# Two-layer mixing block: three sequence branches, memory attention, product-key experts

A Trainium2 kernel in raw Bass, and a series of changes to it. Each change is traced through the code, then its result is given.

The kernel runs two layers as `Fori(0, DEPTH)` loops on the engines, ordered by hand-written semaphores. SP streams weights in groups of four slots through `ring`; ACT writes the high part `w_hi`, Pool or DVE the remainder `w_lo`, and PE multiplies with three partial products. In the expert part, PE turns the selection into PSUM banks 0 and 1, DVE builds the one-hot buffers `one1` and `one2`, and PE spreads them into banks 6 and 7, from which ACT copies the gates and stores them in DRAM. Woven between these batches, PE makes `up` tiles in banks 4 and 5 and ACT applies Gelu into `actv`. DVE then multiplies activations with reloaded gates, PE accumulates the `down` products in banks 0 to 3, and the result is turned back through banks 4 to 7.

## The inputs

The reference program's inputs, by name, type and shape:

~~~text
x: float32 [1, 256, 1024]
mem: float32 [1, 256, 1024]
positions: int32 [1, 256]
ln_mix: float32 [2, 1024]
w_in: float32 [2, 1024, 7936]
lb_param: float32 [2, 512]
hgrn_norm: float32 [2, 512]
swa_sinks: float32 [2, 8]
w_br_hgrn: float32 [2, 512, 1024]
w_br_ret: float32 [2, 512, 1024]
w_br_swa: float32 [2, 512, 1024]
w_out: float32 [2, 1024, 1024]
ln_xq: float32 [2, 1024]
ln_xkv: float32 [2, 1024]
w_xq: float32 [2, 1024, 1024]
w_xk: float32 [2, 1024, 1024]
w_xv: float32 [2, 1024, 1024]
w_xo: float32 [2, 1024, 1024]
ln_ffn: float32 [2, 1024]
peer_wq: float32 [2, 1024, 2048]
peer_keys: float32 [2, 2, 8, 128, 128]
peer_u: float32 [2, 16384, 1024]
peer_v: float32 [2, 16384, 1024]
ln_final: float32 [1024]
~~~

## The kernel

This version passes the check below. Parts that the changes do not touch are left out, as marked.

~~~python
from contextlib import ExitStack
import numpy as np
import concourse.bass as bass
from concourse import mybir
ALU = mybir.AluOpType
ACT = mybir.ActivationFunctionType
AX = mybir.AxisListType
F32 = mybir.dt.float32
F32R = mybir.dt.float32r
BF16 = mybir.dt.bfloat16
I32 = mybir.dt.int32
U32 = mybir.dt.uint32
P = 128
D = 1024
KC = D // P
T = 256
NT = T // P
DEPTH = 2
EPS = 1e-6
TINY = 1e-30
NEG_BIG = -1e30
HEADS = 4
SWA_DIM = 64
N_MEM = 256
XH = 4
PH = 8
TOPK = 16
NK = 128
SLOTS = 4
AHEAD = 96
BATCH = 4
CHUNK = 16
CHUNKS = T // CHUNK
BATCHES = T // BATCH
GB = 8
PURE = 9
MIXED = 2
ALONE = PURE * SLOTS + 2
WOVEN = 20
TURN = 2 * AHEAD - NK
G_RQ, G_RK, G_RV, G_RG, G_SQ, G_SKV, G_HF, G_HQ, G_HI, G_HG = range(10)
G_GATE = 10
G_BR0, G_LATE, G_BR1, G_BR2 = 15, 16, 17, 18
G_BR = (G_BR0, G_BR1, G_BR2)
G_OUT, G_XK, G_XQ, G_XV, G_XO = 19, 21, 23, 25, 27
G_WQ = 29
G_AHEAD = 33
G_MAIN = G_AHEAD + AHEAD // SLOTS
N_MAIN = (NK - AHEAD) // 2
G_TAIL = G_MAIN + N_MAIN
N_TAIL = AHEAD // SLOTS
GROUPS = G_TAIL + N_TAIL
T_RQ, T_RV, T_RG, T_SQ, T_SKV, T_HF, T_HQ, T_HI, T_HG, T_GATE = 0, 8, 12, 16, 20, 24, 28, 32, 36, 40
T_LATE = 64
T_BR = (60, 68, 72)
T_OUT, T_XK, T_XQ, T_XV, T_XO, T_WQ, TILES = 76, 84, 92, 100, 108, 116, 132
P_RV, P_SV, P_HI, P_XV, PAIRS = 0, 2, 3, 5, 9
SQUARES = KC + KC + KC // 2
GATES_OF = (0, KC, 2 * KC)
LEVELS = (0, 1, 2, 4, 8, 16, 32, 64, 128)
CHAIN = 146
def lay_constants():
# ... lines 63 to 67 left out
    freq = np.stack([np.tile(ret, 2), np.tile(swa, 4)], 1)
    def rotation(dim):
        r = np.zeros((P, P), f)
        for p in range(P):
            half = (p % dim) < dim // 2
            r[p + dim // 2 if half else p - dim // 2, p] = -1.0 if half else 1.0
        return r
# ... lines 75 to 95 left out
def build(nc, a):
    ctx = ExitStack()
    with ctx:
        def sb(name, shape, dt=F32):
            return ctx.enter_context(nc.sbuf_tensor(name, shape, dt))
        sems = {}
        def sem(name):
            if name not in sems:
                sems[name] = ctx.enter_context(nc.semaphore(name))
            return sems[name]
# ... lines 106 to 110 left out
        with nc.sbuf_tensor("o_r", [P, 6144], F32R) as o_r:
# ... lines 112 to 123 left out
        sink = small[:, 36:44]
        lower_all = sb("lower_all", [P, DEPTH, HEADS])
        low = sb("low", [P, HEADS])
        oml = sb("oml", [P, HEADS])
        gfin = sb("gfin", [P, KC])
        eps_pair = sb("eps", [P, 2])
        eps, spare = eps_pair[:, 0:1], eps_pair[:, 1:2]
        rinv = sb("rinv", [P, T])
        minv = sb("minv", [P, N_MEM])
        negm = sb("negm", [P, 8])
        mx = sb("mx", [P, 8])
        rsum = sb("rsum", [P, 8])
        esink = sb("esink", [P, 8])
        arena = sb("arena", [P, 27392])
        def part(at, *shape, dt=F32, of=arena):
            n = int(np.prod(shape)) // (2 if dt is BF16 else 1)
            v = of[:, at:at + n]
            if of is arena and dt is not F32:
                v = v.bitcast(dt)
            if len(shape) == 1:
                return v
            names = "abcd"[:len(shape)]
            return v.rearrange(f"p ({' '.join(names)}) -> p {' '.join(names)}",
                               **{k: n for k, n in zip(names, shape)})
        rq = part(0, HEADS, T)
        rk = part(1024, HEADS, T)
# ... lines 150 to 198 left out
        candw = part(18688, PH, TOPK * TOPK)
        hot = part(20736, P, TOPK, dt=BF16)
        cidx = part(21760, PH, TOPK, dt=U32)
        cij = part(21888, 2, P, dt=U32)
        cijb = part(22144, 2, P, dt=BF16)
        cbest = part(22272, NT, PH, TOPK)
        gsum = part(22528, NT, PH)
        work = part(22784, NT, SLOTS, NK)
        best = part(23808, NT, PH, 2, TOPK)
        idx = part(24320, NT, PH, 2, TOPK, dt=U32)
        idxb = part(24832, NT, PH, 2, TOPK, dt=BF16)
        sel = part(22784, NT, 3, P)
        col2 = part(26624, T)
        one1 = part(24576, 2, BATCH, P)
        one2 = part(25600, 2, BATCH, P)
        stage = part(1024, 2, NK, CHUNK, of=o_f)
        gate_tiles = part(1024, 2, CHUNKS, GB, CHUNK, of=o_f)
        y_rows = part(0, NT, D)
        product = part(24576, T)
        lbp = part(P, DEPTH, HEADS)
        branch_r = [part(0, 3, HEADS, T, of=o_r), part(3072, 3, HEADS, T, of=o_r)]
        mn_r = [part(0, KC, N_MEM, of=o_r), part(2048, KC, N_MEM, of=o_r)]
        xo_r = mn_r
        hr = [h_r[:, 0], h_r[:, 1]]
        gated_r = [part(0, 2, T, of=o_r), part(512, 2, T, of=o_r)]
        bank = ctx.enter_context(nc.psum_tensor("banks", [P, 8, 512], F32))
        four = bank[:, 0:4, :]
        w_sel = bank[:, 2:4, 0:P]
        mixed_2 = part(1024, 2, T)
        mixed = [mixed_2 if s == 2 else bank[:, s, :].rearrange("p (c t) -> p c t", c=2) for s in range(SLOTS)]
        def pview(b, banks, pattern, **k):
            return bank[:, b:b + banks, :].rearrange("p b n -> p (b n)").rearrange(pattern, **k)
        def tile_out(n):
            return bank[:, 4 + n % 2, 0:T]
        def batches_of(q):
            n = BATCHES // MIXED
            return range(min(n, q * n // (WOVEN - 2)), min(n, (q + 1) * n // (WOVEN - 2)))
        def bc(ap, axis, n):
            s = list(ap.shape)
            s.insert(axis, n)
            return ap.unsqueeze(axis).to_broadcast(s)
        def loaded(eng, g, s):
            eng.wait_ge(sem(f"slot{s}_loaded"), (g + 1) * 16)
        def used(eng, g, s):
            eng.wait_ge(sem(f"slot{s}_used"), g + 2)
        block = ctx.enter_context(nc.Block())
        @block.sync
        def _(sp):
            sp.dma_start(lbp, a["lb"]).then_inc(sem("lb_loaded"), 16)
            for k in range(0, KC, 2):
                sp.dma_start(x[:, k:k + 2, :], a["x"][:, k:k + 2, :]).then_inc(sem(f"x{k}_loaded"), 16)
            for dst, src in ((smalls[:, :, :], a["small"]), (freq[:, :], a["c_freq"]), (ident[:, :], a["c_ident"]),
                             (iota_f[:, :], a["c_iota"]), (gfin[:, :], a["gfin"])):
                sp.dma_start(dst, src).then_inc(sem("consts"), 16)
            def load(g, s):
                sp.dma_start(ring[:, s, :], a["stream"][bass.ds(g * SLOTS + s, 1)].rearrange("a p n -> (a p) n")
                             ).then_inc(sem(f"slot{s}_loaded"), 16)
            for s in range(SLOTS):
                load(0, s)
            def refill(g, s):
                sp.wait_ge(sem(f"low{s}"), g)
                load(g, s)
            with sp.Fori(0, DEPTH) as l:
                def gate_tile(j, parity):
                    sp.wait_ge(sem("multiplied"), l * NK + j * GB - GB)
                    sp.dma_start(gate_tiles[:, parity], a["gates"][:, :, bass.ds(j * GB, GB), :].rearrange("c p b t -> p c b t")
                                 ).then_inc(sem(f"gate{parity}_loaded"), 16)
                def refills(g, slots=range(SLOTS)):
                    for s in slots:
                        refill(l * GROUPS + g, s)
                with sp.Fori(1, G_MAIN + 1) as g:
                    refills(g)
                for parity in range(2):
                    sp.wait_ge(sem(f"gates_kept{parity}"), l * 128 + 144)
                sp.dma_start(gate_tiles[:, 0], a["gates"][:, :, 0:GB, :].rearrange("c p b t -> p c b t")
                             ).then_inc(sem("gate0_loaded"), 16)
                refills(G_MAIN + 1)
                sp.dma_start(gate_tiles[:, 1], a["gates"][:, :, GB:2 * GB, :].rearrange("c p b t -> p c b t")
                             ).then_inc(sem("gate1_loaded"), 16)
                with sp.Fori(0, N_MAIN // 8 - 1) as i:
                    for r in range(2):
                        for k in range(4):
                            refills(G_MAIN + 2 + 4 * r + k + i * 8)
                        gate_tile(i * 2 + 2 + r, r)
                for k in range(6, 2, -1):
                    refills(G_TAIL - k)
                gate_tile(N_MAIN // 4, 0)
                for k in range(2, -1, -1):
                    refills(G_TAIL - k)
                with sp.Fori(0, N_TAIL // 4 - 1) as i:
                    for r in range(2):
                        refills(G_TAIL + 1 + r * 2 + i * 4, (0, 1))
                        gate_tile(N_MAIN // 4 + 1 + r + i * 2, 1 - r)
                        refills(G_TAIL + 1 + r * 2 + i * 4, (2, 3))
                        refills(G_TAIL + 2 + r * 2 + i * 4)
                refills(GROUPS - 3, (0, 1))
                gate_tile(NK // GB - 1, 1)
                refills(GROUPS - 3, (2, 3))
                refills(GROUPS - 2)
                refills(GROUPS - 1)
                refills(GROUPS)
            for k in range(0, KC, 2):
                sp.wait_ge(sem("final"), k + 2)
                sp.dma_start(a["out"][:, k:k + 2, :], h[:, k:k + 2, :]).then_inc(sem("stored"), 16)
            for s in range(1, SLOTS):
                sp.wait_ge(sem(f"slot{s}_loaded"), (DEPTH * GROUPS + 1) * 16)
            sp.wait_ge(sem("stored"), KC // 2 * 16)
        N_CONST = 5 * 16
        @block.gpsimd
        def _(pool):
            def low_part(g, s):
                pool.wait_ge(sem(f"high{s}"), g + 1)
                pool.tensor_tensor(w_lo[:, s, :], ring[:, s, :], w_hi[:, s, :], ALU.subtract
                                   ).then_inc(sem(f"low{s}"), 1)
            low_part(0, 0)
            with pool.Fori(0, DEPTH) as l:
                for s in range(1, SLOTS):
                    low_part(l * GROUPS, s)
                with pool.Fori(1, G_MAIN) as g:
                    for s in range(SLOTS):
                        low_part(l * GROUPS + g, s)
                low_part(l * GROUPS + GROUPS, 0)
        @block.tensor
        def _(pe):
            pe.wait_ge(sem("setup_dve"), 1)
            pe.sem_inc(sem("spread"), 2)
            for s in range(SLOTS):
                pe.sem_inc(sem(f"slot{s}_used"), 1)
            def rms_sums(src, chunks, ready, at, out):
                pe.wait_ge(ready, at)
                for k in range(chunks):
                    m = pe.matmul(out, ones[:, :], src[:, k, :], start=(k == 0), stop=(k == chunks - 1))
                return m
            def rms_pairs(at, b=6):
                for k in range(KC):
                    if k % 2 == 0:
                        pe.wait_ge(sem("squared"), at + k // 2 + 1)
                    m = pe.matmul(bank[:, b, 0:T], ones[:, :], square[:, k, :], start=(k == 0), stop=(k == KC - 1))
                m.then_inc(sem("summed"), 1)
            rms_pairs(0)
            pe.wait_ge(sem("consts"), N_CONST)
            with pe.Fori(0, DEPTH) as l:
                def ev(name, n=1, per=1):
                    pe.wait_ge(sem(name), l * per + n)
                def settle():
                    pe.sem_inc(sem("pe_settled"), 1)
                def wait_tile(g, s):
                    pe.wait_ge(sem(f"low{s}"), l * GROUPS + g + 1)
                def bank_free(n):
                    pe.wait_ge(sem("bank_free"), l * TILES + n + 1)
                def all_free(n):
                    pe.wait_ge(sem("bank_free"), l * TILES + n + 2)
                def product3(out, lhs, rhs, first, last):
                    pe.matmul(out, lhs[0], rhs[0], start=first, stop=False)
                    pe.matmul(out, lhs[0], rhs[1], start=False, stop=False)
                    return pe.matmul(out, lhs[1], rhs[0], start=False, stop=last)
                def weights(s, k):
                    return [w[:, s, k * P:(k + 1) * P] for w in (w_hi, w_lo)]
                def feature_tile(g, s, n, src, norm=None, pairs=None):
                    wait_tile(g, s)
                    bank_free(n)
                    for k in range(KC):
# ... lines 361 to 364 left out
                        m = product3(tile_out(s), weights(s, k), [v[:, k, :] for v in src], k == 0, k == KC - 1)
                    m.then_inc(sem(f"slot{s}_used"), 1)
                def token_pair(g, s, n, src):
                    wait_tile(g, s)
                    wait_tile(g, s + 1)
                    for t in range(NT):
                        bank_free(n + t)
                        for k in range(KC):
                            m = product3(tile_out(t).rearrange("p (a n) -> p a n", a=2),
                                         [v[:, k, t * P:(t + 1) * P] for v in src],
                                         [w[:, s:s + 2, k * P:(k + 1) * P] for w in (w_hi, w_lo)], k == 0, k == KC - 1)
                        m.then_inc(sem("token_half") if t == 0 else sem(f"slot{s}_used"), 1)
                def token_group(g, n, src):
                    for s in (0, 2):
                        token_pair(g, s, n + s, src)
                def group(g, n, tile, src):
                    for s in range(SLOTS):
                        tile(g, s, n + s, src)
                def groups(g0, count, n0, tile, src):
                    settle()
                    with pe.Fori(0, count) as i:
                        group(g0 + i, n0 + i * SLOTS, tile, src)
# ... lines 387 to 439 left out
                def window_turn(half):
                    ev("win_probs", half + 1, 2)
                    for j in range(4):
                        for n in range(3):
                            m = pe.transpose(bank[:, j, n * P:(n + 1) * P], wp[:, j, n * P:(n + 1) * P], ident[:, :])
                    m.then_inc(sem("win_turned"), 1)
# ... lines 446 to 473 left out
                def level(i, left=left, right=right):
                    ev("level_ready", i + 1, 9)
                    for j in range(HEADS * NT):
                        m = pe.matmul(pview(0, 2, "p (j t) -> p j t", j=8)[:, j, :], left[:, j * P:(j + 1) * P],
                                      right[:, j * P:(j + 1) * P], start=True, stop=True)
                    m.then_inc(sem("level_scored"), 1)
                def level_across():
                    ev("level_ready", 9, 9)
                    for hd in range(HEADS):
                        m = pe.matmul(bank[:, 2, hd * P:(hd + 1) * P], left[:, hd * T:hd * T + P],
                                      right[:, hd * T + P:(hd + 1) * T], start=True, stop=True)
                    m.then_inc(sem("level_scored"), 1)
# ... lines 486 to 494 left out
                def branch_group(b):
                    all_free(T_BR[b])
                    ev("branch_low", (1, 3, 4)[b], 4)
                    for s in range(SLOTS):
                        wait_tile(G_BR[b], s)
                        bank_free(T_BR[b] + s)
                        for j in range(2):
                            for k in range(4):
                                m = product3(bank[:, 4 + s % 2, j * T:(j + 1) * T], weights(s, j * 4 + k),
                                             [v[:, b, k, :] for v in branch_r], k == 0, k == 3)
                        m.then_inc(sem(f"slot{s}_used"), 1)
                branch_group(0)
                ev("hgrn_scores")
# ... lines 508 to 557 left out
                def square_sum(k):
                    pe.wait_ge(sem("squared"), l * SQUARES + KC // 2 + KC + k + 1)
                    return pe.matmul(bank[:, 6, 0:T], ones[:, :],
                                     square[:, k, :] if isinstance(k, int) else
                                     square[:, bass.ds(k, 1), :].rearrange("p a t -> p (a t)"),
                                     start=False, stop=True, skip_group_check=True)
# ... lines 564 to 583 left out
                with pe.Fori(0, 2) as i:
# ... lines 585 to 590 left out
                    key_scores(i, 1)
                def up(g, s, b, parity):
                    wait_tile(g, s)
                    pe.wait_ge(sem("up_free"), l * NK + b + 1)
                    for k in range(KC):
                        m = product3(tile_out(parity), weights(s, k), [v[:, k, :] for v in hr], k == 0, k == KC - 1)
                    m.then_inc(sem(f"slot{s}_used"), 1)
                def up_group(i):
                    for s in range(SLOTS):
                        up(G_AHEAD + i, s, i * SLOTS + s, s)
                settle()
                with pe.Fori(0, PURE) as i:
                    up_group(i)
                def selection_turn(t):
                    ev("selected", t + 1, NT)
                    for n in range(3):
                        m = pe.transpose(bank[:, t, n * P:(n + 1) * P], sel[:, t, n, :], ident[:, :])
                    m.then_inc(sem("sel_turned"), 1)
                ev("keys_out", 6, 4)
                for t in range(NT):
                    selection_turn(t)
                    up(G_AHEAD + PURE, t, PURE * SLOTS + t, t)
                def spread(j, parity):
                    pe.wait_ge(sem("hot_ready"), l * BATCHES + j + 1)
                    pe.wait_ge(sem("spread_free"), l * BATCHES + j + 1)
                    for t in range(BATCH):
                        m = pe.matmul(bank[:, 6 + parity, t * P:(t + 1) * P], one1[:, parity, t, :], one2[:, parity, t, :],
                                      start=True, stop=True)
                    m.then_inc(sem("spread"), 1)
                settle()
                with pe.Fori(0, MIXED) as i:
                    for q in range(WOVEN):
                        for j in batches_of(q):
                            spread(i * (BATCHES // MIXED) + j, j % 2)
                        up(G_AHEAD + PURE + (q + 2) // SLOTS + i * (WOVEN // SLOTS), (q + 2) % SLOTS,
                           ALONE + q + i * WOVEN, q)
                ev("sel_turned_out", 2, 2)
                for b in range(4):
                    pe.matmul(bank[:, b, :], zeros[:, :], bc(zeros[:, :], 1, 4), start=True, stop=True)
                for q in range(ALONE + MIXED * WOVEN, AHEAD):
                    up(G_AHEAD + q // SLOTS, q % SLOTS, q, q)
                def down(g, s, n, parity):
                    wait_tile(g, s)
                    pe.wait_ge(sem("gated"), l * NK + n + 1)
                    for t in range(NT):
                        for u, v in ((0, 0), (1, 0), (0, 1)):
                            for half in range(2):
                                m = pe.matmul(bank[:, 2 * t + half, :], gated_r[v][:, parity, t * P:(t + 1) * P],
                                              (w_hi, w_lo)[u][:, s, half * 512:(half + 1) * 512],
                                              start=False, stop=True, skip_group_check=True)
                        m.then_inc(sem(f"slot{s}_used") if t else sem("down_half"), 1)
                settle()
                with pe.Fori(0, N_MAIN) as i:
                    for r in range(2):
                        up(G_MAIN + i, 2 * r, AHEAD + i * 2 + r, r)
                        down(G_MAIN + i, 2 * r + 1, i * 2 + r, r)
                settle()
                with pe.Fori(0, N_TAIL) as i:
                    for s in range(SLOTS):
                        down(G_TAIL + i, s, NK - AHEAD + i * SLOTS + s, s % 2)
                pe.wait_ge(sem("up_free"), l * NK + NK + 2)
                for t in range(NT):
                    for k in range(KC):
                        if k % 4 == 0:
                            ev(f"y_out{t}{k // 4}")
                        m = pe.transpose(bank[:, 4 + k // 2, (k % 2) * T + t * P:(k % 2) * T + (t + 1) * P],
                                         y_rows[:, t, k * P:(k + 1) * P], ident[:, :])
                        if t and k % 2:
                            m.then_inc(sem("y_turned"), 1)
                rms_pairs(l * SQUARES + KC // 2 + 2 * KC, 0)
        @block.scalar
        def _(act):
            def high_part(g, s):
                loaded(act, g, s)
                act.activation(w_hi[:, s, :], ring[:, s, :], ACT.Copy).then_inc(sem(f"high{s}"), 1)
            act.wait_ge(sem("lb_shifted"), 1)
            act.activation(lbp, lower_all[:, :, :], ACT.Exp).then_inc(sem("lb_exp"), 1)
            act.activation(spare[:, :], eps[:, :], ACT.Sqrt)
            for k in range(0, KC, 2):
                act.wait_ge(sem(f"x{k}_loaded"), 16)
                act.activation(square[:, k:k + 2, :], x[:, k:k + 2, :], ACT.Square).then_inc(sem("squared"), 1)
            act.sem_inc(sem("bank_free"), 2)
# ... lines 673 to 678 left out
            def take_root(n, b=6):
                act.wait_ge(sem("summed"), n + 1)
                act.activation(rinv[:, :], bank[:, b, 0:T], ACT.Sqrt, bias=eps[:, :], scale=1.0 / D
                               ).then_inc(sem("rooted"), 1)
            take_root(0)
            high_part(0, 0)
            with act.Fori(0, DEPTH) as l:
                def ev(name, n=1, per=1):
                    act.wait_ge(sem(name), l * per + n)
                def copied(n):
                    act.wait_ge(sem("bank_free"), l * TILES + n + 2)
                def split_next(g, s):
                    used(act, l * GROUPS + g, s)
                    high_part(l * GROUPS + g + 1, s)
                def parts(src, dst, made, at, per, done):
                    ev(made, at, per)
                    act.activation(dst, src, ACT.Copy).then_inc(sem(done), 1)
                def high_parts(n):
                    for k in range(KC):
                        parts(h[:, k, :], hr[0][:, k, :], "h_made", n * KC + k + 1, 3 * KC, "h_high")
# ... lines 699 to 707 left out
                def evac(g, s, dst):
                    used(act, l * GROUPS + g, s)
                    act.activation(dst, tile_out(s).rearrange("p (a t) -> p a t", a=dst.shape[1]), ACT.Copy
                                   ).then_inc(sem("bank_free"), 1)
                    high_part(l * GROUPS + g + 1, s)
                def evac_group(g, out, n0=0):
                    for s in range(SLOTS):
                        evac(g, s, out(n0 + s))
                def evac_groups(g0, count, out):
                    with act.Fori(0, count) as i:
                        evac_group(g0 + i, out, i * SLOTS)
                def pass_group(g):
                    for s in range(SLOTS):
                        split_next(g, s)
                def by_feature(dst):
                    return lambda n: dst[:, bass.ds(n, 1), :]
                def evac_pair(g, s, pair, dst, cols=2 * P):
                    ev("token_half", pair + 1, PAIRS)
                    act.activation(dst(0), tile_out(0)[:, 0:cols], ACT.Copy).then_inc(sem("bank_free"), 1)
                    used(act, l * GROUPS + g, s)
                    act.activation(dst(1), tile_out(1)[:, 0:cols], ACT.Copy).then_inc(sem("bank_free"), 1)
                    act.sem_inc(sem(f"slot{s + 1}_used"), 1)
                    high_part(l * GROUPS + g + 1, s)
                    high_part(l * GROUPS + g + 1, s + 1)
                def evac_tokens(g, pair, dst, n0=0):
                    for s in (0, 2):
                        evac_pair(g, s, pair + s // 2,
                                  lambda t: dst[:, t, bass.ds((n0 + s) * P, 2 * P)])
# ... lines 736 to 766 left out
                def window_turned(half):
                    ev("win_turned", half + 1, 2)
                    act.activation(wpt, bank[:, 0:4, 0:3 * P], ACT.Copy).then_inc(sem("win_turned_out"), 1)
                def window_out(half):
                    ev("win_summed", half + 1, 2)
                    p0 = half * SWA_DIM
                    act.activation(branch_r[0][p0:p0 + SWA_DIM, 1, :, :],
                                   pview(6, 2, "p (h t) -> p h t", h=4)[p0:p0 + SWA_DIM], ACT.Copy
                                   ).then_inc(sem("branch_high"), 1)
# ... lines 776 to 778 left out
                def hi_out(s):
                    evac_pair(G_HI, s, P_HI + s // 2, lambda t: hi[:, t, s * P:(s + 2) * P])
                def gate_out(q):
                    evac(G_GATE + q // SLOTS, q % SLOTS, gates[:, q:q + 1, :])
# ... lines 783 to 819 left out
                def scores_across():
                    ev("level_scored", 9, 9)
                    act.activation(st[:, :, P:2 * P], bank[:, 2, :].rearrange("p (h t) -> p h t", h=HEADS), ACT.Copy
                                   ).then_inc(sem("cross_out"), 1)
                def gates_on(g0, n):
                    return act.activation(gates[:, g0:g0 + n, :], gates[:, g0:g0 + n, :], ACT.Sigmoid)
# ... lines 826 to 852 left out
                def square_of(k, n):
                    act.wait_ge(sem("bank_free"), l * TILES + n + k + 3)
                    act.activation(square[:, k, :], x[:, k, :], ACT.Square).then_inc(sem("squared"), 1)
# ... lines 856 to 895 left out
                with act.Fori(0, 2) as i:
                    def scores_out(r):
                        act.wait_ge(sem("keys_scored"), l * 4 + i * 2 + r + 1)
                        act.wait_ge(sem("keys_read"), l * 4 + i * 2 + r + 1)
                        act.activation(kscore[:, r], bank[:, 2 * r:2 * r + 2, :].rearrange("p t (k n) -> p t k n", k=SLOTS),
                                       ACT.Copy).then_inc(sem("keys_out"), 1)
                    evac_group(G_WQ + i * 2, by_feature(pq))
                    for k in range(SLOTS):
# ... lines 904 to 906 left out
                    scores_out(1)
                def gelu(g, s, parity, slot):
                    used(act, l * GROUPS + g, s)
                    act.activation(actv[:, slot, :] if isinstance(slot, int) else
                                   actv[:, bass.ds(slot, 1), :].rearrange("p a t -> p (a t)"),
                                   tile_out(parity), ACT.Gelu).then_inc(sem("up_free"), 1)
                    high_part(l * GROUPS + g + 1, s)
                def gelu_group(i):
                    for s in range(SLOTS):
                        gelu(G_AHEAD + i, s, s, i * SLOTS + s)
                with act.Fori(0, PURE - 1) as i:
                    gelu_group(i)
                ev("cand_max", NT, NT)
                act.activation(cbest, cbest, ACT.Exp).then_inc(sem("cand_exp"), 1)
                gelu_group(PURE - 1)
                for t in range(NT):
                    ev("sel_turned", t + 1, 2)
                    act.activation(w_sel[:, t, :], bank[:, t, 2 * P:3 * P], ACT.Copy)
                    act.activation(col2[:, t * P:(t + 1) * P], bank[:, t, P:2 * P], ACT.Copy
                                   ).then_inc(sem("sel_turned_out"), 1)
                    gelu(G_AHEAD + PURE, t, t, PURE * SLOTS + t)
                ev("keys_read", 6, 4)
                def spread_out(j, parity, chunk, at):
                    act.wait_ge(sem("spread"), l * BATCHES + j + 3)
                    act.activation(chunk[:, :, at:at + BATCH],
                                   bank[:, 6 + parity, :].rearrange("p (t b) -> p b t", t=BATCH), ACT.Copy
                                   ).then_inc(sem("spread_free"), 1)
                per_chunk = CHUNK // BATCH
                with act.Fori(0, MIXED) as i:
                    for q in range(WOVEN):
                        for j in batches_of(q):
                            kept = sem(f"gates_kept{j // per_chunk % 2}")
# ... lines 939 to 942 left out
                            if j % per_chunk == per_chunk - 1:
                                act.wait_ge(sem("spread_free"), l * BATCHES + i * (BATCHES // MIXED) + j + 3)
                                act.dma_start(a["gates"][bass.ds(i * (CHUNKS // MIXED) + j // per_chunk, 1)].rearrange(
                                    "c p b t -> (c p) b t"), chunk).then_inc(kept, 16)
                        gelu(G_AHEAD + PURE + (q + 2) // SLOTS + i * (WOVEN // SLOTS), (q + 2) % SLOTS, q,
                             ALONE + q + i * WOVEN)
                for q in range(ALONE + MIXED * WOVEN, AHEAD):
                    gelu(G_AHEAD + q // SLOTS, q % SLOTS, q, q)
                def gated_high(m, parity):
                    act.wait_ge(sem("multiplied"), l * NK + m + 1)
                    act.activation(gated_r[0][:, parity, :], product, ACT.Copy
                                   ).then_inc(sem("gated_high"), 1)
# ... lines 955 to 969 left out
                act.activation(spare[:, :], eps[:, :], ACT.Sqrt)
                def y_out(t, half):
                    act.activation(y_rows[:, t, half * 512:(half + 1) * 512], bank[:, 2 * t + half, :], ACT.Copy
                                   ).then_inc(sem(f"y_out{t}{half}"), 1)
                ev("down_half", NK, NK)
                y_out(0, 0)
# ... lines 976 to 986 left out
        def _(dve):
            chained = [0]
            def link(ins):
                chained[0] += 1
                ins.then_inc(sem("setup_chain"), 1)
                dve.wait_ge(sem("setup_chain"), chained[0])
            dve.memset(eps[:, :], EPS)
# ... lines 994 to 1028 left out
            with dve.Fori(0, DEPTH) as l:
                chained = [0]
                def link(ins):
                    chained[0] += 1
                    ins.then_inc(sem("chain"), 1)
                    dve.wait_ge(sem("chain"), l * CHAIN + chained[0])
                def ev(name, n=1, per=1):
                    dve.wait_ge(sem(name), l * per + n)
                def settle():
                    dve.sem_inc(sem("settled"), 1)
                def out_of_banks(n):
                    dve.wait_ge(sem("bank_free"), l * TILES + n + 2)
                def low_of(dst, src, hi, high, at, per, done):
                    ev(high, at, per)
                    dve.tensor_tensor(dst, src, hi, ALU.subtract).then_inc(sem(done), 1)
                def normalised(n, gain):
                    def low(k):
                        low_of(hr[1][:, k, :], h[:, k, :], hr[0][:, k, :], "h_high", n * KC + k + 1, 3 * KC, "h_ready")
                    scaled(l * 3 + n, gain, "h_made", low)
# ... lines 1048 to 1072 left out
                def rope(dst, rotated, tmp, n, tiles):
                    link(dve.tensor_tensor(tmp, rotated, bc(sinb[:, n, :], 1, tiles), ALU.mult))
                    link(dve.tensor_tensor(dst, dst, bc(cosb[:, n, :], 1, tiles), ALU.mult))
                    return dve.tensor_tensor(dst, dst, tmp, ALU.add)
# ... lines 1077 to 1097 left out
                def window_low(half):
                    p0 = half * SWA_DIM
                    low_of(branch_r[1][p0:p0 + SWA_DIM, 1, :, :],
                           pview(6, 2, "p (h t) -> p h t", h=4)[p0:p0 + SWA_DIM],
                           branch_r[0][p0:p0 + SWA_DIM, 1, :, :], "branch_high", 2 + half, 4, "branch_low")
# ... lines 1103 to 1134 left out
                def log_sums():
                    ev("log_forget")
                    link(dve.scalar_tensor_tensor(cum, small_f, float(-60 * np.log(2.0) / 2.0 ** 60), cum,
                                                  ALU.mult, ALU.add))
                st2 = st.rearrange("p h (n t) -> p h n t", n=3)[:, :, 0:3:2, :]
                scored = pview(0, 2, "p (h n t) -> p h n t", h=HEADS, n=2)
                def halves(v, m):
                    return v.rearrange("p (b s m) -> p b s m", s=2, m=m)
                def span_of(m):
                    c = halves(cum, m)
                    dve.tensor_tensor(halves(span, m)[:, :, 0, :], bc(c[:, :, 0, m - 1], 2, m), c[:, :, 0, :],
                                      ALU.subtract).then_inc(sem("span_ready"), 1)
                def take_level(i):
                    ev("level_scored", i + 1, 9)
# ... lines 1149 to 1152 left out
                def first_span():
                    window_low(0)
                    log_sums()
                    span_of(1)
# ... lines 1157 to 1177 left out
                def low_mixed(s):
                    low_of(hr[1][:, 2 * s:2 * s + 2, :], mixed[s], hr[0][:, 2 * s:2 * s + 2, :],
                           "mixed_high", s + 1, SLOTS, "mixed_low")
# ... lines 1181 to 1211 left out
                link(dve.reciprocal(rinv[:, :], rinv[:, :]))
                dve.tensor_tensor(hgo, summed, bc(rinv[:, :], 1, HEADS), ALU.mult).then_inc(sem("hgrn_out"), 1)
                gate_branch(1, (0,))
                low_of(branch_r[1][:, 2, :, :], hgo, branch_r[0][:, 2, :, :], "branch_high", 4, 4, "branch_low")
# ... lines 1216 to 1238 left out
                link(dve.reciprocal(rsum[:, :], rsum[:, :]))
                dve.tensor_tensor(xp, xp, bc(rsum[:, :], 2, N_MEM), ALU.mult).then_inc(sem("x_probs"), 1)
                xs = four.rearrange("p b (c m) -> p (b c) m", c=2)
                for b in range(4):
# ... lines 1243 to 1248 left out
                    def every(op):
                        for row in rows:
                            m = op(*row)
                        link(m)
# ... lines 1253 to 1270 left out
                for t in range(NT):
# ... lines 1272 to 1282 left out
                    for side in range(2):
                        link(dve.tensor_tensor(hot, bc(cijb[:, side, :], 2, TOPK), bc(iota[:, 0:TOPK], 1, P), ALU.is_equal))
                        hot4 = hot.rearrange("p (h k) i -> p h k i", h=PH)
                        link(dve.tensor_tensor(hot4, hot4, bc(idxb[:, t, :, side, :], 2, TOPK), ALU.mult))
                        link(dve.tensor_reduce(sel[:, t, side, :], hot, AX.X, ALU.add))
                        if t == NT - 1:
                            if side == 0:
                                ev("cand_exp")
                                link(dve.tensor_reduce(gsum, cbest, AX.X, ALU.add))
                                link(dve.reciprocal(gsum, gsum))
                            dve.tensor_tensor(sel[:, side, 2, :].rearrange("p (h k) -> p h k", h=PH), cbest[:, side],
                                              bc(gsum[:, side], 2, TOPK), ALU.mult).then_inc(sem("selected"), 1)
                def one_hots(i, j, parity):
                    dve.wait_ge(sem("spread"), l * BATCHES + i * (BATCHES // MIXED) + j + 1)
                    dve.tensor_tensor(one1[:, parity], bc(iota_f[:, :], 1, BATCH),
                                      bc(bank[:, bass.ds(i, 1), j * BATCH:(j + 1) * BATCH].rearrange("p a t -> p (a t)"), 2, P),
                                      ALU.is_equal)
                    for t in range(BATCH):
                        at = bass.ds(i * P + j * BATCH + t, 1)
                        ins = dve.scalar_tensor_tensor(one2[:, parity, t, :], iota_f[:, :], col2[:, at],
                                                       w_sel[:, bass.ds(i, 1), j * BATCH + t:j * BATCH + t + 1].rearrange("p a t -> p (a t)").to_broadcast([P, P]), ALU.is_equal, ALU.mult)
                    ins.then_inc(sem("hot_ready"), 1)
                def low_part(g, s):
                    dve.wait_ge(sem(f"high{s}"), l * GROUPS + g + 1)
                    dve.tensor_tensor(w_lo[:, s, :], ring[:, s, :], w_hi[:, s, :], ALU.subtract
                                      ).then_inc(sem(f"low{s}"), 1)
                settle()
                with dve.Fori(0, MIXED) as i:
                    dve.wait_ge(sem("sel_turned_out"), l * NT + i + 1)
                    for q in range(WOVEN):
                        for j in batches_of(q):
                            one_hots(i, j, j % 2)
                def multiply(m, slot, parity, b):
                    a3 = actv[:, slot, :] if isinstance(slot, int) else \
                        actv[:, bass.ds(slot, 1), :].rearrange("p a t -> p (a t)")
                    if not (isinstance(m, int) and m == 0):
                        dve.wait_ge(sem("gated"), l * NK + m)
                    dve.tensor_tensor(product.rearrange("p (c t) -> p c t", c=CHUNKS),
                                      a3.rearrange("p (c t) -> p c t", c=CHUNKS), gate_tiles[:, parity, :, b, :], ALU.mult
                                      ).then_inc(sem("multiplied"), 1)
                def gated_low(m, parity):
                    dve.wait_ge(sem("gated_high"), l * NK + m + 1)
                    dve.tensor_tensor(gated_r[1][:, parity, :], product, gated_r[0][:, parity, :],
                                      ALU.subtract).then_inc(sem("gated"), 1)
                settle()
                low_part(G_MAIN, 0)
                low_part(G_MAIN, 1)
                dve.wait_ge(sem("up_free"), l * NK + AHEAD + 2)
                ev("gate0_loaded", 16, 128)
                multiply(0, TURN, 0, 0)
                gated_low(0, 0)
                def main(i, last):
                    for r in range(16):
                        n, g = i * 16 + r, G_MAIN + i * 8 + r // 2
                        used(dve, l * GROUPS + g - 1 + r % 2, 3 - 2 * (r % 2))
                        if r % 8 == 7:
                            dve.wait_ge(sem(f"gate{1 - r // 8}_loaded"), l * 128 + i * 16 + 16 * (1 + r // 8))
                        multiply(n + 1, 0 if last and r == 15 else TURN + n + 1, (r + 1) // 8 % 2, (r + 1) % 8)
                        low_part(g + r % 2, 2 - 2 * (r % 2))
                        gated_low(n + 1, (r + 1) % 2)
                        low_part(g + r % 2, 3 - 2 * (r % 2))
# ... lines 1344 to 1348 left out
                def tail(i, last):
                    for r in range(16):
                        s, g = r % 4, G_TAIL + i * 4 + r // 4
                        n = NK - AHEAD + i * 16 + r
                        if not (last and r == 15):
                            used(dve, l * GROUPS + g - (s == 0), (s - 1) % 4)
                            dve.wait_ge(sem("up_free"), l * NK + n + 4)
                            if r % 8 == 7:
                                dve.wait_ge(sem(f"gate{1 - r // 8}_loaded"), l * 128 + N_MAIN * 2 + i * 16 + 16 * (1 + r // 8))
                            multiply(n + 1, i * 16 + r + 1, (r + 1) // 8 % 2, (r + 1) % 8)
                            gated_low(n + 1, (r + 1) % 2)
# ... lines 1360 to 1377 left out
def kernel(x, mem, positions, ln_mix, w_in, lb_param, hgrn_norm, swa_sinks, w_br_hgrn, w_br_ret, w_br_swa, w_out,
# ... lines 1379 to 1382 left out
    def by_chunk(v):
        v = np.asarray(v)
        return np.ascontiguousarray(v.reshape(v.shape[:-1] + (-1, P)).swapaxes(-1, -2))
    def tiles(w):
        rows, cols = w.shape
        return w.reshape(rows // P, P, cols // P, P).transpose(2, 1, 0, 3).reshape(cols // P, P, -1)
# ... lines 1389 to 1393 left out
        def put(g, t, s=0):
            out[g * SLOTS + s:g * SLOTS + s + len(t)] = t
# ... lines 1396 to 1432 left out
    aps = {n: nc.dram_tensor(f"in_{n}", v.shape, mybir.dt.from_np(v.dtype), kind="ExternalInput").ap()
           for n, v in arrays.items()}
    aps["gates"] = nc.dram_tensor("gates_dram", (CHUNKS, P, NK, CHUNK), F32, kind="Internal").ap()
    aps["out"] = nc.dram_tensor("out_dram", (P, KC, T), F32, kind="ExternalOutput").ap()
# ... lines 1437 to 1441 left out
~~~

## The check

Each version is built for the chip and then run in the instruction-level simulator with its race detector on. The run must end, and the outputs must be finite and agree with the reference within bounds. A version can fail by a data race (a PSUM bank conflict among them), a semaphore race, a deadlock, NaN or inf, wrong values, a read of memory that it has not written, or a refusal by the build. The simulator fills memory that was never written with NaN and refuses most reads of bytes that still belong to an earlier tile.

## Change 1, to the kernel above

~~~diff
--- before.py
+++ after.py
@@ -36,7 +36,7 @@
 PURE = 9
 MIXED = 2
 ALONE = PURE * SLOTS + 2
-WOVEN = 20
+WOVEN = 24
 TURN = 2 * AHEAD - NK
 G_RQ, G_RK, G_RV, G_RG, G_SQ, G_SKV, G_HF, G_HQ, G_HI, G_HG = range(10)
 G_GATE = 10
@@ -134,6 +134,8 @@
         mx = sb("mx", [P, 8])
         rsum = sb("rsum", [P, 8])
         esink = sb("esink", [P, 8])
+        with nc.sbuf_tensor("arena_r", [P, 27392], F32R) as arena_r:
+            pass
         arena = sb("arena", [P, 27392])
         def part(at, *shape, dt=F32, of=arena):
             n = int(np.prod(shape)) // (2 if dt is BF16 else 1)
@@ -209,8 +211,9 @@
         idxb = part(24832, NT, PH, 2, TOPK, dt=BF16)
         sel = part(22784, NT, 3, P)
         col2 = part(26624, T)
-        one1 = part(24576, 2, BATCH, P)
-        one2 = part(25600, 2, BATCH, P)
+        w_head_r = part(26880, T, of=arena_r)
+        one1 = part(5120, 2, BATCH, P, of=o_r)
+        one2 = part(24576, 2, BATCH, 2, P, of=arena_r)
         stage = part(1024, 2, NK, CHUNK, of=o_f)
         gate_tiles = part(1024, 2, CHUNKS, GB, CHUNK, of=o_f)
         y_rows = part(0, NT, D)
@@ -223,7 +226,7 @@
         gated_r = [part(0, 2, T, of=o_r), part(512, 2, T, of=o_r)]
         bank = ctx.enter_context(nc.psum_tensor("banks", [P, 8, 512], F32))
         four = bank[:, 0:4, :]
-        w_sel = bank[:, 2:4, 0:P]
+        w_pair = bank[:, 2, :].rearrange("p (u t) -> p u t", u=2)
         mixed_2 = part(1024, 2, T)
         mixed = [mixed_2 if s == 2 else bank[:, s, :].rearrange("p (c t) -> p c t", c=2) for s in range(SLOTS)]
         def pview(b, banks, pattern, **k):
@@ -614,8 +617,9 @@
                     pe.wait_ge(sem("hot_ready"), l * BATCHES + j + 1)
                     pe.wait_ge(sem("spread_free"), l * BATCHES + j + 1)
                     for t in range(BATCH):
-                        m = pe.matmul(bank[:, 6 + parity, t * P:(t + 1) * P], one1[:, parity, t, :], one2[:, parity, t, :],
-                                      start=True, stop=True)
+                        for u in range(2):
+                            m = pe.matmul(bank[:, 6 + parity, t * P:(t + 1) * P], one1[:, parity, t, :],
+                                          one2[:, parity, t, u, :], start=(u == 0), stop=(u == 1))
                     m.then_inc(sem("spread"), 1)
                 settle()
                 with pe.Fori(0, MIXED) as i:
@@ -921,7 +925,7 @@
                 gelu_group(PURE - 1)
                 for t in range(NT):
                     ev("sel_turned", t + 1, 2)
-                    act.activation(w_sel[:, t, :], bank[:, t, 2 * P:3 * P], ACT.Copy)
+                    act.activation(w_head_r[:, t * P:(t + 1) * P], bank[:, t, 2 * P:3 * P], ACT.Copy)
                     act.activation(col2[:, t * P:(t + 1) * P], bank[:, t, P:2 * P], ACT.Copy
                                    ).then_inc(sem("sel_turned_out"), 1)
                     gelu(G_AHEAD + PURE, t, t, PURE * SLOTS + t)
@@ -1299,8 +1303,8 @@
                                       ALU.is_equal)
                     for t in range(BATCH):
                         at = bass.ds(i * P + j * BATCH + t, 1)
-                        ins = dve.scalar_tensor_tensor(one2[:, parity, t, :], iota_f[:, :], col2[:, at],
-                                                       w_sel[:, bass.ds(i, 1), j * BATCH + t:j * BATCH + t + 1].rearrange("p a t -> p (a t)").to_broadcast([P, P]), ALU.is_equal, ALU.mult)
+                        ins = dve.scalar_tensor_tensor(one2[:, parity, t], bc(iota_f[:, :], 1, 2), col2[:, at],
+                                                       w_pair[:, :, at].to_broadcast([P, 2, P]), ALU.is_equal, ALU.mult)
                     ins.then_inc(sem("hot_ready"), 1)
                 def low_part(g, s):
                     dve.wait_ge(sem(f"high{s}"), l * GROUPS + g + 1)
@@ -1309,6 +1313,11 @@
                 settle()
                 with dve.Fori(0, MIXED) as i:
                     dve.wait_ge(sem("sel_turned_out"), l * NT + i + 1)
+                    at = bass.ds(i * P, P)
+                    dve.tensor_tensor(w_pair[:, 1, at], bank[:, bass.ds(i, 1), 2 * P:3 * P].rearrange("p a t -> p (a t)"),
+                                      w_head_r[:, at], ALU.subtract)
+                    dve.tensor_copy(w_pair[:, 0, at], w_head_r[:, at]).then_inc(sem("weights_split"), 1)
+                    dve.wait_ge(sem("weights_split"), l * MIXED + i + 1)
                     for q in range(WOVEN):
                         for j in batches_of(q):
                             one_hots(i, j, j % 2)
~~~

The change runs the spread matmuls in `F32R` with weights split into head and remainder, moves `one1` and `one2`, and sets `WOVEN` to 24. Two things are to be checked: whether `one1`, `one2` and `w_head_r` occupy bytes free of live data while in use, and whether `w_head_r` and both parts of `w_pair` are complete and ordered before DVE reads them.

`one2` takes words 24576 to 26623, the range that the two old buffers shared; `col2` ends at 26879 and `w_head_r` at 27135, inside 27392. `arena_r` is released just before the equally large `arena` is allocated, so both name the same bytes. `one1` takes words 5120 to 6143 of `o_r`. `stage` and `gate_tiles` stop at 5120, `gated_r` at 1024. `branch_r[1]` does reach 6144, but PE's `branch_group` matmuls read it ahead of the selection turns in PE's program. No other printed part is live in these bytes.

ACT's head copy precedes the `col2` copy that raises `sel_turned_out`, its queue is first-in first-out, and DVE awaits `l * NT + i + 1`. DVE writes the remainder, then the head; the second write raises `weights_split`, two per layer, awaited as `l * MIXED + i + 1` before `one_hots`.

ACT's copies of the turned selection read only banks 0 and 1 and write SBUF, so bank 2 is DVE's until PE's zeroing matmuls, which follow the last `hot_ready`. `start=(u == 0)` adds remainder to head. With `WOVEN` 24 the batches still end at 32 per trip, and the closing ups run from 86 to 95.

Verdict: it passes the check.

Result: the version passed the check.

## Change 2, to the kernel above

~~~diff
--- before.py
+++ after.py
@@ -208,7 +208,7 @@
         idx = part(24320, NT, PH, 2, TOPK, dt=U32)
         idxb = part(24832, NT, PH, 2, TOPK, dt=BF16)
         sel = part(22784, NT, 3, P)
-        col2 = part(26624, T)
+        selT = part(26624, 3, T)
         one1 = part(24576, 2, BATCH, P)
         one2 = part(25600, 2, BATCH, P)
         stage = part(1024, 2, NK, CHUNK, of=o_f)
@@ -223,7 +223,6 @@
         gated_r = [part(0, 2, T, of=o_r), part(512, 2, T, of=o_r)]
         bank = ctx.enter_context(nc.psum_tensor("banks", [P, 8, 512], F32))
         four = bank[:, 0:4, :]
-        w_sel = bank[:, 2:4, 0:P]
         mixed_2 = part(1024, 2, T)
         mixed = [mixed_2 if s == 2 else bank[:, s, :].rearrange("p (c t) -> p c t", c=2) for s in range(SLOTS)]
         def pview(b, banks, pattern, **k):
@@ -300,8 +299,6 @@
             for k in range(0, KC, 2):
                 sp.wait_ge(sem("final"), k + 2)
                 sp.dma_start(a["out"][:, k:k + 2, :], h[:, k:k + 2, :]).then_inc(sem("stored"), 16)
-            for s in range(1, SLOTS):
-                sp.wait_ge(sem(f"slot{s}_loaded"), (DEPTH * GROUPS + 1) * 16)
             sp.wait_ge(sem("stored"), KC // 2 * 16)
         N_CONST = 5 * 16
         @block.gpsimd
@@ -310,14 +307,14 @@
                 pool.wait_ge(sem(f"high{s}"), g + 1)
                 pool.tensor_tensor(w_lo[:, s, :], ring[:, s, :], w_hi[:, s, :], ALU.subtract
                                    ).then_inc(sem(f"low{s}"), 1)
-            low_part(0, 0)
+            for s in range(SLOTS):
+                low_part(0, s)
             with pool.Fori(0, DEPTH) as l:
-                for s in range(1, SLOTS):
-                    low_part(l * GROUPS, s)
-                with pool.Fori(1, G_MAIN) as g:
+                with pool.Fori(1, G_AHEAD + PURE + 1) as g:
                     for s in range(SLOTS):
                         low_part(l * GROUPS + g, s)
-                low_part(l * GROUPS + GROUPS, 0)
+                for s in range(SLOTS):
+                    low_part(l * GROUPS + GROUPS, s)
         @block.tensor
         def _(pe):
             pe.wait_ge(sem("setup_dve"), 1)
@@ -921,9 +918,9 @@
                 gelu_group(PURE - 1)
                 for t in range(NT):
                     ev("sel_turned", t + 1, 2)
-                    act.activation(w_sel[:, t, :], bank[:, t, 2 * P:3 * P], ACT.Copy)
-                    act.activation(col2[:, t * P:(t + 1) * P], bank[:, t, P:2 * P], ACT.Copy
-                                   ).then_inc(sem("sel_turned_out"), 1)
+                    act.activation(selT[:, :, t * P:(t + 1) * P],
+                                   bank[:, t, 0:3 * P].rearrange("p (a t) -> p a t", a=3),
+                                   ACT.Copy).then_inc(sem("sel_turned_out"), 1)
                     gelu(G_AHEAD + PURE, t, t, PURE * SLOTS + t)
                 ev("keys_read", 6, 4)
                 def spread_out(j, parity, chunk, at):
@@ -1292,15 +1289,14 @@
                                 link(dve.reciprocal(gsum, gsum))
                             dve.tensor_tensor(sel[:, side, 2, :].rearrange("p (h k) -> p h k", h=PH), cbest[:, side],
                                               bc(gsum[:, side], 2, TOPK), ALU.mult).then_inc(sem("selected"), 1)
-                def one_hots(i, j, parity):
-                    dve.wait_ge(sem("spread"), l * BATCHES + i * (BATCHES // MIXED) + j + 1)
+                def one_hots(j, parity):
+                    dve.wait_ge(sem("spread"), l * BATCHES + j + 1)
                     dve.tensor_tensor(one1[:, parity], bc(iota_f[:, :], 1, BATCH),
-                                      bc(bank[:, bass.ds(i, 1), j * BATCH:(j + 1) * BATCH].rearrange("p a t -> p (a t)"), 2, P),
-                                      ALU.is_equal)
+                                      bc(selT[:, 0, bass.ds(j * BATCH, BATCH)], 2, P), ALU.is_equal)
                     for t in range(BATCH):
-                        at = bass.ds(i * P + j * BATCH + t, 1)
-                        ins = dve.scalar_tensor_tensor(one2[:, parity, t, :], iota_f[:, :], col2[:, at],
-                                                       w_sel[:, bass.ds(i, 1), j * BATCH + t:j * BATCH + t + 1].rearrange("p a t -> p (a t)").to_broadcast([P, P]), ALU.is_equal, ALU.mult)
+                        at = bass.ds(j * BATCH + t, 1)
+                        ins = dve.tensor_scalar(one2[:, parity, t, :], iota_f[:, :], selT[:, 1, at], selT[:, 2, at],
+                                                ALU.is_equal, ALU.mult)
                     ins.then_inc(sem("hot_ready"), 1)
                 def low_part(g, s):
                     dve.wait_ge(sem(f"high{s}"), l * GROUPS + g + 1)
@@ -1311,7 +1307,8 @@
                     dve.wait_ge(sem("sel_turned_out"), l * NT + i + 1)
                     for q in range(WOVEN):
                         for j in batches_of(q):
-                            one_hots(i, j, j % 2)
+                            one_hots(i * (BATCHES // MIXED) + j, j % 2)
+                        low_part(G_AHEAD + PURE + 1 + q // SLOTS + i * (WOVEN // SLOTS), q % SLOTS)
                 def multiply(m, slot, parity, b):
                     a3 = actv[:, slot, :] if isinstance(slot, int) else \
                         actv[:, bass.ds(slot, 1), :].rearrange("p a t -> p (a t)")
@@ -1325,6 +1322,9 @@
                     dve.tensor_tensor(gated_r[1][:, parity, :], product, gated_r[0][:, parity, :],
                                       ALU.subtract).then_inc(sem("gated"), 1)
                 settle()
+                for g in range(G_AHEAD + PURE + 1 + MIXED * WOVEN // SLOTS, G_MAIN):
+                    for s in range(SLOTS):
+                        low_part(g, s)
                 low_part(G_MAIN, 0)
                 low_part(G_MAIN, 1)
                 dve.wait_ge(sem("up_free"), l * NK + AHEAD + 2)
~~~

The change gathers the turned selection in `selT`, moves later low parts from Pool to DVE, regroups Pool's layer-boundary low parts, and drops SP's last load waits. Two things are to be checked: whether `selT` stays intact until the last `one_hots` reads it, and whether `high{s}` reaches the count that Pool's closing `low_part` awaits for every slot in every layer.

`selT` takes words 26624 to 27391, the last 768 of the arena; `one2` ends at 26623 and `product` at 24831. ACT fills columns 0 to 127 of its three rows, then 128 to 255, and DVE awaits `l * NT + i + 1` before reading half `i`. The next layer's copy waits on `sel_turned`, which follows a `selected` that DVE raises after its last `one_hots`. `selT` stays intact.

Pool's `low_part(g, s)` awaits `high{s}` at `g + 1`. The closing loop asks for group `l * GROUPS + GROUPS` in all four slots: 98 after layer 0, 195 after layer 1.

ACT's lead differs by slot. `high_part(0, 0)` stands before its layer loop, and each trip covers 97 groups, so slot 0 reaches 1 + 2 * 97 = 195. Slots 1 to 3 take their group 0 inside the layer, as the removed Pool lines did, and reach 2 * 97 = 194. SP's removed waits covered exactly their unsplit last loads. After layer 0, ACT's second trip supplies 98. After layer 1 no third trip exists: Pool finishes slot 0, then waits on `high1` at 194 for 195, and the block cannot end.

Verdict: it deadlocks.

Result: the version deadlocked.

~~~text
DeadlockException: Deadlock detected!
simulate(): machine quiescent with 8 timeline(s) still parked — deadlock:
  The program has branches, so an instruction said to be still to come may never run.
  Core 0: PL is stuck at I-1064 (TensorTensor, kernel.py:308): high1 (Sem122) is 194 and must be >= 195. Everything found on this core that adds to it has run; ACT I-8997 (Activation, kernel.py:662) is the last in program order.
  Core 0: ACT is stuck at I-13872 (EventSemaphore): barrier_Pool_Activation_PE_DVE_SP_release (Sem97) is 0 and must be >= 1. PL I-13881 (EventSemaphore) would add 4, but comes 8 instructions after I-1064, where PL is stuck.
[cut]
~~~

## Change 3, to the kernel above

~~~diff
--- before.py
+++ after.py
@@ -208,7 +208,7 @@
         idx = part(24320, NT, PH, 2, TOPK, dt=U32)
         idxb = part(24832, NT, PH, 2, TOPK, dt=BF16)
         sel = part(22784, NT, 3, P)
-        col2 = part(26624, T)
+        selT = part(26624, 3, T)
         one1 = part(24576, 2, BATCH, P)
         one2 = part(25600, 2, BATCH, P)
         stage = part(1024, 2, NK, CHUNK, of=o_f)
@@ -223,7 +223,6 @@
         gated_r = [part(0, 2, T, of=o_r), part(512, 2, T, of=o_r)]
         bank = ctx.enter_context(nc.psum_tensor("banks", [P, 8, 512], F32))
         four = bank[:, 0:4, :]
-        w_sel = bank[:, 2:4, 0:P]
         mixed_2 = part(1024, 2, T)
         mixed = [mixed_2 if s == 2 else bank[:, s, :].rearrange("p (c t) -> p c t", c=2) for s in range(SLOTS)]
         def pview(b, banks, pattern, **k):
@@ -300,8 +299,6 @@
             for k in range(0, KC, 2):
                 sp.wait_ge(sem("final"), k + 2)
                 sp.dma_start(a["out"][:, k:k + 2, :], h[:, k:k + 2, :]).then_inc(sem("stored"), 16)
-            for s in range(1, SLOTS):
-                sp.wait_ge(sem(f"slot{s}_loaded"), (DEPTH * GROUPS + 1) * 16)
             sp.wait_ge(sem("stored"), KC // 2 * 16)
         N_CONST = 5 * 16
         @block.gpsimd
@@ -314,7 +311,7 @@
             with pool.Fori(0, DEPTH) as l:
                 for s in range(1, SLOTS):
                     low_part(l * GROUPS, s)
-                with pool.Fori(1, G_MAIN) as g:
+                with pool.Fori(1, G_AHEAD + PURE + 1) as g:
                     for s in range(SLOTS):
                         low_part(l * GROUPS + g, s)
                 low_part(l * GROUPS + GROUPS, 0)
@@ -921,9 +918,9 @@
                 gelu_group(PURE - 1)
                 for t in range(NT):
                     ev("sel_turned", t + 1, 2)
-                    act.activation(w_sel[:, t, :], bank[:, t, 2 * P:3 * P], ACT.Copy)
-                    act.activation(col2[:, t * P:(t + 1) * P], bank[:, t, P:2 * P], ACT.Copy
-                                   ).then_inc(sem("sel_turned_out"), 1)
+                    act.activation(selT[:, :, t * P:(t + 1) * P],
+                                   bank[:, t, 0:3 * P].rearrange("p (a t) -> p a t", a=3),
+                                   ACT.Copy).then_inc(sem("sel_turned_out"), 1)
                     gelu(G_AHEAD + PURE, t, t, PURE * SLOTS + t)
                 ev("keys_read", 6, 4)
                 def spread_out(j, parity, chunk, at):
@@ -1292,15 +1289,14 @@
                                 link(dve.reciprocal(gsum, gsum))
                             dve.tensor_tensor(sel[:, side, 2, :].rearrange("p (h k) -> p h k", h=PH), cbest[:, side],
                                               bc(gsum[:, side], 2, TOPK), ALU.mult).then_inc(sem("selected"), 1)
-                def one_hots(i, j, parity):
-                    dve.wait_ge(sem("spread"), l * BATCHES + i * (BATCHES // MIXED) + j + 1)
+                def one_hots(j, parity):
+                    dve.wait_ge(sem("spread"), l * BATCHES + j + 1)
                     dve.tensor_tensor(one1[:, parity], bc(iota_f[:, :], 1, BATCH),
-                                      bc(bank[:, bass.ds(i, 1), j * BATCH:(j + 1) * BATCH].rearrange("p a t -> p (a t)"), 2, P),
-                                      ALU.is_equal)
+                                      bc(selT[:, 0, bass.ds(j * BATCH, BATCH)], 2, P), ALU.is_equal)
                     for t in range(BATCH):
-                        at = bass.ds(i * P + j * BATCH + t, 1)
-                        ins = dve.scalar_tensor_tensor(one2[:, parity, t, :], iota_f[:, :], col2[:, at],
-                                                       w_sel[:, bass.ds(i, 1), j * BATCH + t:j * BATCH + t + 1].rearrange("p a t -> p (a t)").to_broadcast([P, P]), ALU.is_equal, ALU.mult)
+                        at = bass.ds(j * BATCH + t, 1)
+                        ins = dve.tensor_scalar(one2[:, parity, t, :], iota_f[:, :], selT[:, 1, at], selT[:, 2, at],
+                                                ALU.is_equal, ALU.mult)
                     ins.then_inc(sem("hot_ready"), 1)
                 def low_part(g, s):
                     dve.wait_ge(sem(f"high{s}"), l * GROUPS + g + 1)
@@ -1311,7 +1307,8 @@
                     dve.wait_ge(sem("sel_turned_out"), l * NT + i + 1)
                     for q in range(WOVEN):
                         for j in batches_of(q):
-                            one_hots(i, j, j % 2)
+                            one_hots(i * (BATCHES // MIXED) + j, j % 2)
+                        low_part(G_AHEAD + PURE + 1 + q // SLOTS + i * (WOVEN // SLOTS), q % SLOTS)
                 def multiply(m, slot, parity, b):
                     a3 = actv[:, slot, :] if isinstance(slot, int) else \
                         actv[:, bass.ds(slot, 1), :].rearrange("p a t -> p (a t)")
@@ -1325,6 +1322,9 @@
                     dve.tensor_tensor(gated_r[1][:, parity, :], product, gated_r[0][:, parity, :],
                                       ALU.subtract).then_inc(sem("gated"), 1)
                 settle()
+                for g in range(G_AHEAD + PURE + 1 + MIXED * WOVEN // SLOTS, G_MAIN):
+                    for s in range(SLOTS):
+                        low_part(g, s)
                 low_part(G_MAIN, 0)
                 low_part(G_MAIN, 1)
                 dve.wait_ge(sem("up_free"), l * NK + AHEAD + 2)
~~~

The change keeps the turned selection in `selT` in SBUF, moves the low parts of the later ahead groups from Pool to DVE, and removes SP's final `slot{s}_loaded` waits. Two things are to be checked: whether the Pool-to-DVE handover makes each slot's low part once, in order and without a cycle of waits, and whether the run ends properly with those last loads unawaited.

Pool's inner loop now ends at group 42. DVE makes groups 43 to 52 in the `MIXED` loop, 53 to 56 after it, and goes on at `G_MAIN`, 57. At the seam, DVE's group 43 awaits `high{s}`, which ACT raises in `gelu` of group 42, after PE's `up` that awaited Pool's low part of group 42. Each part is made once, in order.

Number the up tiles. At step `q` of trip `i`, DVE's low part is for tile 40 + q + 20i and needs the `gelu` of tile 36 + q + 20i. ACT's step `q` handles tile 38 + q + 20i, so that `gelu` lies two steps back; tiles 36 and 37 precede the loop. PE's `up` at step `q` needs DVE's low part of step `q` - 2. All three engines take a step's batches before its tile, and `one_hots` awaits the spread of two batches back. No wait points forward, so no cycle closes.

SP issues the loads of `refills(GROUPS)` before its four stores. Both span 128 partitions, hence all 16 engines. By the Trainium skill's page "DMA: Bandwidth & Descriptors", an engine's semaphore increment lands after its earlier writes. `stored` at 64 therefore implies that these loads have landed.

Verdict: it passes the check.

Result: the version passed the check.
